# A change to a kernel

A Trainium2 kernel in raw Bass. Each change is traced through the code before it is run; then its result is given, and at the end why.

## The inputs

From the reference program:

~~~python
D_MODEL = 1024
BATCH = 1
SEQ = 512
DEPTH = 2
HEAD_DIM = 64
FOURIER_WIDTH = D_MODEL // 4
FOURIER_CH = HEAD_DIM
N_FOURIER_GROUPS = FOURIER_WIDTH // FOURIER_CH
ATTN_WIDTH = D_MODEL // 2
N_Q_HEADS = ATTN_WIDTH // HEAD_DIM
N_KV_HEADS = 2
KV_WIDTH = N_KV_HEADS * HEAD_DIM
MEM_WIDTH = D_MODEL // 4
N_MEM_HEADS = MEM_WIDTH // HEAD_DIM
N_MEM = 256
MIX_WIDTH = FOURIER_WIDTH + ATTN_WIDTH + MEM_WIDTH
IN_WIDTH = FOURIER_WIDTH + ATTN_WIDTH + 2 * KV_WIDTH + MEM_WIDTH
WINDOW = 128
BLOCK = 128
ROPE_THETA = 10000.0
D_FF = -(-8 * D_MODEL // (3 * 256)) * 256
EPS = 1e-6
NEG_INF = -1e30
D_FF_2 = 2816
NORM_EPS = 1e-6
LRU_WIDTH = 512
LRU_HEADS = 8
LRU_HEAD_DIM = LRU_WIDTH // LRU_HEADS
LRU_CONV_WIDTH = 4
LRU_C = 8.0
MLA_HEADS = 8
QK_NOPE_DIM = 64
QK_ROPE_DIM = 32
V_HEAD_DIM = 64
Q_LORA_RANK = 384
KV_LORA_RANK = 256
Q_BLOCK = 128
CONV_CH = 512
CONV_WIDTH = 31
N_BRANCH = 3
IN_A = 2 * LRU_WIDTH
IN_B = Q_LORA_RANK + KV_LORA_RANK + QK_ROPE_DIM
def setup_inputs(seed=0):
    out = dict(first_inputs(seed))
    for name, value in second_inputs(seed + 1).items():
        if name != "x":
            out[name + "_2"] = value
    return out
def setup_inputs(seed=0):
    import zlib
    import numpy as np
    out = dict(_drawn_inputs(seed))
    spreads = {}
    factors = {'sink': 8.0,
     'ffn1_norm_2': 8.0,
     'mix_norm_2': 4.463,
     'lru_conv_b_2': 2.886,
     'lru_b_gate_2': 25.369,
     'q_norm_2': 8.0,
     'kv_norm_2': 8.0,
     'conv_dw_b_2': 20.977,
     'conv_ln_g_2': 64.0,
     'conv_ln_b_2': 64.0,
     'conv_b_out_2': 47.665,
     'ffn2_norm_2': 8.0,
     'final_norm_2': 21.48,
     'b_in_2': 2.826}
    for name, (base, spread) in spreads.items():
        noise = np.random.default_rng([zlib.crc32(name.encode()), seed]).standard_normal(out[name].shape)
        drawn = base * np.exp(spread * noise) if base else spread * noise
        out[name] = __import__('jax').numpy.asarray(drawn.astype(out[name].dtype))
    for name, factor in factors.items():
        out[name] = (out[name] * factor).astype(out[name].dtype)
    return out
~~~

## The kernel

This version passes the check below. Parts that the changes do not touch are left out, as marked.

~~~python
from contextlib import ExitStack
import numpy as np
import concourse.bass as bass
from concourse import mybir
F32 = mybir.dt.float32
F32R = mybir.dt.float32r
I32 = mybir.dt.int32
ALU = mybir.AluOpType
ACT = mybir.ActivationFunctionType
P = 128
DEPTH = 2
SEQ = 512
# ... lines 13 to 18 left out
HEAD = 64
# ... lines 20 to 26 left out
MLA_HEADS = 8
QK = 96
PE_DIM = 32
# ... lines 30 to 32 left out
IN_C = IN_B + Q_RANK + KV_RANK + PE_DIM
# ... lines 34 to 43 left out
PARAM_ROWS = [
    ("g_pre_mix", 8), ("g_mem", 8), ("g_grp", 8), ("g_post_mix", 8), ("g_pre_ffn", 8),
    ("g_post_ffn", 8), ("ffn1_norm", 8), ("mix_norm", 8), ("b_a", 8), ("b_b", 5), ("b_kpe", 1),
# ... lines 47 to 52 left out
    at, columns = 0, {}
# ... lines 54 to 58 left out
    at = -(-at // P) * P
    columns["dw_w"] = (at, P)
    return columns, at // P + DEPTH
def rope_frequencies():
    half1 = HEAD // 2
    f1 = np.exp(np.float32(-np.log(10000.0)) * np.arange(half1, dtype=np.float32) * np.float32(2.0 / HEAD))
# ... lines 65 to 71 stand in the diff
    for r in range(n):
        base, j = r - r % (2 * half), r % (2 * half)
        if j < half:
            m[base + j + half, r] = -1.0
        else:
            m[base + j - half, r] = 1.0
    return m
CONSTS = {}
def constants():
    parts = []
    def add(name, a):
        wide = np.zeros((P, a.shape[1]), np.float32)
        wide[:a.shape[0]] = a
        CONSTS[name] = (sum(p.shape[1] for p in parts), a.shape[1])
        parts.append(wide)
    i = np.arange(P)
# ... lines 88 to 94 stand in the diff
    rot = rotate_half(P, HEAD // 2)
    add("rot_q", rot)
    for j in range(2):
        dup = np.zeros((P, P), np.float32)
        dup[HEAD * j + i % HEAD, i] = 1.0
        add(f"dup{j}", dup)
        add(f"rot_k{j}", dup @ rot)
    n = np.arange(HEAD)
    ang = 2 * np.pi * ((n[:, None] * n[None, :]) % HEAD) / HEAD
    for name, m in (("dft_cos", np.cos(ang) / 8.0), ("dft_sin", -np.sin(ang) / 8.0)):
        add(name, np.kron(np.eye(2), m).astype(np.float32))
    return np.ascontiguousarray(np.concatenate(parts, axis=1).astype(np.float32))
def sequence_dft():
    n = np.arange(SEQ // 2)
    k = np.concatenate([np.arange(0, SEQ, 2), np.arange(1, SEQ, 2)])
    ang = 2 * np.pi * ((n[:, None] * k[None, :]) % SEQ) / SEQ
    return np.ascontiguousarray(
        (np.stack([np.cos(ang), np.sin(ang)], axis=1) / np.sqrt(SEQ)).astype(np.float32))
class Tally:
    wrong = []
    carrier = None
    def __init__(self, eng_name):
        self.eng_name = eng_name
        self.n, self.turn, self.per_turn = {}, None, {}
        self.unit = self.split = self.group = 0
    def apart(self, eng):
        if self.turn is not None:
            eng.sem_inc(self.carrier, 1)
    def one(self, name, by=1):
        self.n[name] = self.n.get(name, 0) + by
        return by
    def now(self, name):
        value = self.n.get(name, 0)
        if self.turn is not None and self.per_turn.get(name, 0):
            value = self.turn * self.per_turn[name] + value
        return value
    def next(self, name, by=1):
        self.one(name, by)
        return self.now(name)
    def turns(self, eng, first, end, per_turn, label):
        start = dict(self.n)
        eng.sem_inc(self.carrier, 1)
        with eng.Fori(first, end) as turn:
            self.per_turn = per_turn
            self.turn = turn
# ... lines 140 to 142 left out
            yield turn
# ... lines 144 to 151 left out
            self.turn = None
# ... lines 153 to 175 left out
def two_blocks(nc, t, out):
# ... lines 177 to 185 left out
    KB = 1024
    ident = place("ident", [P, P])
    ones = place("ones", [P, P])
    rot_pe = place("rot_pe", [P, P])
# ... lines 190 to 204 left out
    cosT = place("cosT", [P, SEQ])
    sinT = place("sinT", [P, SEQ])
    X = place("X", [P, 4, SEQ])
# ... lines 208 to 224 left out
    REGION_B = top[0]
# ... lines 226 to 259 left out
        at = {"S1": 2 * slot, "S4": 2 * slot + 1, "A22": 4}[name]
# ... lines 261 to 265 left out
        at = ("S1", "S4").index(name)
# ... lines 267 to 285 left out
        at = b1[0]
        b1[0] += 4 * int(np.prod(shape[1:]))
        assert b1[0] <= top[0]
        return place(name, shape, dt, at=at)
# ... lines 290 to 317 left out
    REGION_T = b1[0]
# ... lines 319 to 326 left out
    craw = place("craw", [P, 6, SEQ], at=REGION_B + 32 * KB)
# ... lines 328 to 331 left out
    q_head = place("q_head", [P, MLA_HEADS, SEQ], at=REGION_T)
    kv_head = place("kv_head", [P, MLA_HEADS, SEQ], at=REGION_T + 16 * KB)
    v_head = place("v_head", [P, TC, MLA_HEADS * HEAD], at=REGION_T + 32 * KB)
# ... lines 335 to 339 left out
    def window_quads(q, k, v):
        quads = []
        for kv in range(2):
            for b in range(TC):
                first, end = max(b - 1, 0), min(b + 2, TC)
                rows = []
                for r in range(4):
                    half, chunk = (r // 2) * HEAD, 2 * kv + r % 2
                    rows.append((q[half:half + HEAD, chunk, b * P:(b + 1) * P],
                                 k[half:half + HEAD, kv, first * P:end * P]))
                vs = [[v[:, j, kv * HEAD:(kv + 1) * HEAD]] * 2 for j in range(first, end)]
# ... lines 351 to 354 left out
    def memory_quads(q, k, v):
        quads = []
        for pair in range(MEM_HEADS // 2):
            for c in range(2):
                rows = []
                for r in range(4):
                    half, b = (r // 2) * HEAD, 2 * c + r % 2
                    rows.append((q[half:half + HEAD, pair, b * P:(b + 1) * P], k[half:half + HEAD, pair, :]))
                vs = [[v[:, j, h * HEAD:(h + 1) * HEAD] for h in (2 * pair, 2 * pair + 1)] for j in range(MEM // P)]
# ... lines 364 to 369 left out
    with stack:
        G = [stack.enter_context(nc.psum_tensor(f"products{i}", [P, 2, SEQ], F32)) for i in range(2)]
        B4, B5, B6, B7 = (stack.enter_context(nc.psum_tensor(f"small{i}", [P, SEQ], F32)) for i in range(4))
        sems = {}
        def sem(name):
            sems[name] = stack.enter_context(nc.semaphore(name))
            return sems[name]
# ... lines 377 to 409 left out
        mem_loaded, c1_loaded, wf_zeroed, wf_loaded, dft_loaded = (
            sem(n) for n in ("mem_loaded", "c1_loaded", "wf_zeroed", "wf_loaded", "dft_loaded"))
# ... lines 412 to 417 stand in the diff
        t_ready, pt_ready, o_ready, o_used = (sem(n) for n in ("t_ready", "pt_ready", "o_ready", "o_used"))
        fill_done, fill_read = sem("fill_done"), sem("fill_read")
        gate_zeroed, gate_loaded = sem("gate_zeroed"), sem("gate_loaded")
        branch_ready = sem("branch_ready")
        bias_done, xa_ready = sem("bias_done"), sem("xa_ready")
# ... lines 423 to 436 left out
        def col(name, l, c, last=P):
            first, step = columns[name]
            return params[0:last, l * step + first + c:l * step + first + c + 1]
        row_order = (3, 2, 1, 0)
        score_banks = [B4[:], B5[:], B6[:], B7[:]]
        fill_bank, out_bank = G[0][:, 0, :], G[0][:, 1, :]
        first_columns = G[1][:, 0, 0:n_first]
# ... lines 444 to 458 left out
        def turn_bank(n):
            return G[1][:, n % 2, :]
# ... lines 461 to 465 left out
        def mla_turn_bank(h, last=False):
            return (B4, B5)[h % 2][:] if last or h >= last_heads else turn_bank(h)
        mla_out = [G[0][:, 0, :], G[0][:, 1, :]]
# ... lines 469 to 477 left out
        def token_banks(p):
            return ([G[p][:, 0, :], G[p][:, 1, :], G[1 - p][:, 0, :], G[1 - p][:, 1, :]], [B4[:], B5[:], B6[:], B7[:]])
# ... lines 480 to 482 left out
        def z_bank(pair):
            return G[pair][:, 0, 0:HALF]
        def y_bank(pair):
            return G[pair][:, 1, 0:HALF]
        def w_bank(pair):
            return (B4, B5)[pair][:, 0:HALF]
# ... lines 489 to 501 left out
        def _(sp):
# ... lines 503 to 523 left out
            def head_unit(w, l, first, heads, width, nk):
# ... lines 525 to 529 left out
                for part in (slice(0, HEAD), slice(HEAD, width)):
                    n = heads * (part.stop - part.start)
                    for k in range(nk):
                        sp.dma_start(raw[:, s, at + k * n:at + (k + 1) * n].rearrange("p (h e) -> p h e", h=heads),
                                     src[:, k, first:first + heads, part]).then_inc(raw_loaded[s], 16)
# ... lines 535 to 604 left out
        def _(pe):
# ... lines 606 to 661 left out
            def by_tokens(hi, lo, halves, before, last_stage=False):
# ... lines 663 to 690 left out
                def turn(i, t):
# ... lines 692 to 812 left out
            def latent_attention(first_heads, other_heads, later_queries):
# ... lines 814 to 820 left out
                def turn(h, blocks, last=False):
# ... lines 822 to 828 left out
                def product(pair, blocks):
# ... lines 830 to 947 left out
            for l in range(DEPTH):
# ... lines 949 to 961 left out
                beside = sums_beside()
# ... lines 963 to 970 left out
                def keys(j):
                    for bank, name in ((B4, f"dup{j}"), (B5, f"rot_k{j}")):
                        if j:
                            pe.wait_ge(rot_used, c.next("rot_used"))
                        pe.matmul(bank[:], c1[name][:], zkv[:, 0, :], start=True, stop=True).then_inc(rot_ready, 1)
# ... lines 976 to 998 left out
                def rotated_queries(first):
                    pe.wait_ge(read_out[spare], c.next(f"read_out{spare}"))
                    for i in range(2):
                        pe.matmul(G[spare][:, i, :], c1["rot_q"][:], qT[:, first + i, :],
                                  start=True, stop=True).then_inc(rot_ready, 1)
# ... lines 1004 to 1009 left out
                pe.wait_ge(rot_used, c.next("rot_used", 2))
# ... lines 1011 to 1076 left out
                def score(i):
# ... lines 1078 to 1080 left out
                    if i == 0:
                        pe.wait_ge(rope_ready, c.next("rope_ready", 4))
                    if i == TC:
                        pe.wait_ge(rope_ready, c.next("rope_ready", 2))
# ... lines 1085 to 1090 left out
                for i in range(len(quads) + 1):
                    if i <= ahead_from:
                        score(i)
                    if i:
                        qd = quads[i - 1]
                        blocks = qd["n"] // P
                        def turn(j):
# ... lines 1098 to 1101 left out
                        def product(j):
# ... lines 1103 to 1130 left out
                def before(u, n, t, k):
                    if (u, n, t) == (0, 2, 0):
                        spread_groups(mix_totals[1:2], (B5[:],))
# ... lines 1134 to 1143 left out
            for l in range(DEPTH):
# ... lines 1145 to 1155 left out
                def recurrence_gates(i):
# ... lines 1157 to 1159 left out
                    for j in range(2):
                        pe.matmul((B4, B5, B6, B7)[i % 2 * 2 + j][:], gate_w[:, i, j, :], xa[:, i, :],
# ... lines 1162 to 1170 left out
                wide_n = P + PE_DIM
                piece([(P, [(k * wide_n, a_hi[:, k, :], a_lo[:, k, :]) for k in range(DC)])])
                piece([(QK, [(k * wide_n + HEAD, a_hi[:, k, :], a_lo[:, k, :]) for k in range(DC)])])
# ... lines 1174 to 1178 left out
                piece(full_two_parts, tell=max(sum(RANKS, ())),
                      hooks={(0, 2): rank_sums, (1, 5): lambda: spread_groups(totals, (B4[:], B5[:]))})
                pe.wait_ge(al_ready, c.next("al_ready", 2))
                def heads_piece(blocks, copied=False):
# ... lines 1183 to 1186 left out
                    for b, terms in enumerate(blocks):
                        for k, (still, moving) in enumerate(terms):
                            for q, (i, j) in enumerate(((0, 0), (0, 1), (1, 0))):
                                mm = pe.matmul(G[pair][:, b, :], still[i], moving[j],
# ... lines 1191 to 1195 left out
                def head_columns(k, width, heads, part):
# ... lines 1197 to 1200 left out
                    return [w[:, s, at + heads.start * size:at + heads.stop * size] for w in (w_hi, w_lo)]
                take_unit()
                keys, values = slice(0, HEAD), slice(HEAD, P)
                for g in range(2):
                    heads_piece([[(both(3 + k, slice((2 * g + b) * P, (2 * g + b + 1) * P)),
                                   head_columns(k, P, slice(0, MLA_HEADS), values)) for k in range(2)] for b in range(2)])
# ... lines 1207 to 1238 stand in the diff
                pe.wait_ge(branch_ready, c.next("branch_ready", LC))
                def eight(at):
                    return (P, [(at + k * P, a_hi[:, k, :], a_lo[:, k, :]) for k in range(DC)])
                def four(at, width, hi, lo):
                    return (P, [(at + k * width, hi[:, k, :], lo[:, k, :]) for k in range(LC)])
                for j in range(DC // 2):
                    for b in range(2):
# ... lines 1246 to 1249 left out
                        if (j, b) == (DC // 2 - 1, 0):
                            pe.wait_ge(conv_done, c.next("conv_done"))
                            for i in range(LC):
                                mm = pe.matmul(B4[:], ones[:], conv[:, i, :], start=i == 0, stop=i == LC - 1)
                            mm.then_inc(mean_ready, 1)
                    take_unit()
                    for b in range(2):
                        piece([four(b * P, 2 * P, ya_hi, ya_lo), four(UNIT // 2 + b * P, 2 * P, yb_hi, yb_lo)])
                        if (j, b) == (DC // 2 - 1, 0):
                            sum_groups([conv_squares[0]], columns=B5[:])
# ... lines 1260 to 1284 left out
        def _(act):
# ... lines 1286 to 1318 left out
            def highs_of_x(gain, l, fresh=True):
                for i in range(DC):
# ... lines 1321 to 1323 left out
                    act.activation(a_hi[:, i, :], xT[:, i, :], ACT.Copy, scale=col(gain, l, i)).then_inc(ah_ready, 1)
            def operand_and_squares(gain, l):
                split_hi()
                for i in range(DC):
                    act.wait_ge(x_ready, c.next("x_ready"))
                    c.apart(act)
                    act.activation(a_hi[:, i, :], xT[:, i, :], ACT.Copy, scale=col(gain, l, i)).then_inc(ah_ready, 1)
# ... lines 1331 to 1338 left out
            def high_and_square(chunks, gain):
                group_read()
                c.apart(act)
                for i in chunks if gain else ():
                    c.apart(act)
                    act.activation(a_hi[:, i, :], xT[:, i, :], ACT.Copy, scale=col(*gain, i)).then_inc(ah_ready, 1)
# ... lines 1345 to 1349 left out
            def seven():
# ... lines 1351 to 1382 left out
                for i in range(N_PLAIN):
# ... lines 1384 to 1403 left out
                    else:
# ... lines 1405 to 1409 left out
                        act.activation(X[:, 2:4, :], G[p][:], ACT.Copy).then_inc(read_out[p], c.one(f"read_out{p}"))
# ... lines 1411 to 1533 left out
            def latent_attention(leave, left):
                def exponentials(i, rows):
                    for r in rows if i < MLA_HEADS else ():
                        if r == row_order[0]:
                            act.wait_ge(m_ready, c.next("m_ready"))
                        tile, at = prob_of[i][:, mla_row(r)], 4 * i + r
                        e = act.activation(tile, tile, ACT.Exp, bias=stats[:, 3, at:at + 1], scale=QK ** -0.5,
                                           accum_out=stats[:, 1, at:at + 1])
                        if r == row_order[-1]:
                            e.then_inc(e_ready, 1)
                def turned(half, n, last=False):
                    act.wait_ge(t_ready, c.next("t_ready"))
                    act.activation(mla_turned[half][:, 0:n], mla_turn_bank(2 * pair + half, last)[:, 0:n],
                                   ACT.Copy).then_inc(pt_ready, 1)
                exponentials(0, row_order)
                exponentials(1, row_order)
                for pair in range(MLA_HEADS // 2):
                    b, a = 2 * pair + 2, 2 * pair + 3
                    if 2 * pair == last_heads:
                        split_hi()
                    if pair == 0:
                        turned(0, SEQ)
                        turned(1, SEQ)
                        exponentials(b, row_order)
                    else:
                        exponentials(b, (3,))
                        turned(0, SEQ)
                        exponentials(b, (2,))
                        turned(1, SEQ)
                        exponentials(b, (1, 0))
                    turned(0, SEQ - P)
                    turned(1, SEQ - P)
                    if pair == 0:
                        left(LEFT_CHUNKS[:3])
                    else:
                        leave()
                    before_last = 2 * pair + 2 == last_heads
                    exponentials(a, (3,) if before_last else (3, 2))
                    turned(0, SEQ - P, before_last)
                    turned(1, SEQ - P, before_last)
                    exponentials(a, (2, 1, 0) if before_last else (1, 0))
                    if pair == 0:
                        left(LEFT_CHUNKS[3:])
                leave()
# ... lines 1578 to 1591 left out
            for i in range(FIRST_CHUNKS):
                act.wait_ge(turned, i + 1)
                act.activation(xT[:, i, :], (B4, B5, B6, B7)[i][:], ACT.Copy).then_inc(xt_first, 1)
# ... lines 1595 to 1597 left out
            for i in range(DC):
# ... lines 1599 to 1604 left out
                act.activation(a_hi[:, i, :], xT[:, i, :], ACT.Copy, scale=col("g_pre_mix", 0, i)).then_inc(ah_ready, 1)
            c.one("x_ready", DC)
            for l in range(DEPTH):
                if l == 0:
# ... lines 1609 to 1612 left out
                    act.activation(params[:, P:n_param_tiles * P], B4[:, 0:(n_param_tiles - 1) * P], ACT.Copy).then_inc(turn_copied, 1)
# ... lines 1614 to 1625 left out
                for i in range(DC):
                    act.activation(m_hi[:, i, :], memT[:, i, :], ACT.Copy, scale=col("g_mem", l, i)).then_inc(ah_ready, 1)
# ... lines 1628 to 1710 left out
            for l in range(DEPTH):
                ffn("ffn1_norm", l, False, between=(positions, lambda: sine(sinT, 3), lambda: sine(cosT, 0), softplus), next_gain=("mix_norm", l), early=l > 0)
                def conv_gate(j):
                    group_read()
                    c.apart(act)
                    act.activation(X[:, 3, :], X[:, 3, :], ACT.Sigmoid, bias=col("b_c", l, LC + j)).then_inc(bias_done, 1)
# ... lines 1717 to 1719 left out
                for j in range(4):
# ... lines 1721 to 1723 left out
                    for b in range(2):
                        i = 2 * j + b
                        dst = lru_in[:, i, :] if j < 2 else gelu[:, i - LC, :]
                        act.activation(dst, X[:, 2 + b, :], ACT.Identity if j < 2 else ACT.Gelu_apprx_tanh,
                                       bias=col("b_a", l, i)).then_inc(bias_done, 1)
                for i in range(LC):
                    for j, name in enumerate(("b_r", "b_i")):
                        act.wait_ge(gates_ready, c.next("gates_ready"))
                        c.apart(act)
                        act.activation(sig[:, i, j, :], (B4, B5, B6, B7)[i % 2 * 2 + j][:], ACT.Sigmoid,
                                       bias=col(name, l, i)).then_inc(sig_ready, 1)
# ... lines 1735 to 1757 left out
                for j in range(4):
# ... lines 1759 to 1765 left out
                    if j < 2:
                        for b in range(2):
                            act.activation(craw[:, 2 * j + b, :], X[:, 2 + b, :], ACT.Identity,
                                           bias=col("b_b", l, 2 * j + b)).then_inc(bias_done, 1)
                    elif j == 2:
# ... lines 1771 to 1777 stand in the diff
                    if j == 1:
                        for i in range(LC):
                            high_of_lru(i)
                        act.wait_ge(branch_ready, c.next("branch_ready", LC))
                    if j in (1, 2):
                        act.wait_ge(bias_done, c.now("bias_done"))
                        c.apart(act)
                        for i in (0, 1, 2, 3) if j == 1 else (4,):
                            act.activation(rank_squares[i], craw[:, i, :], ACT.Square).then_inc(sq_ready, 1)
                act.wait_ge(chunks_read, c.next("chunks_read"))
                for i in sum(RANKS, ()):
                    act.wait_ge(src_ready, c.next("src_ready"))
                    act.activation(a_hi[:, i, :], craw[:, i, :], ACT.Copy).then_inc(ah_ready, 1)
                act.wait_ge(piece_done, c.next("piece_done"))
                split_hi(6)
                def even_heads(tile, first):
# ... lines 1794 to 1796 left out
                    act.activation(tile[0:HEAD, first:first + 4:2, :], G[p][0:HEAD, :, :], ACT.Copy).then_inc(even_read, 1)
                def whole_piece(dst, blocks, done=None):
# ... lines 1799 to 1801 left out
                    copied = act.activation(dst, G[p][:, 0:blocks, :], ACT.Copy)
# ... lines 1803 to 1809 left out
                c.one("bias_done")
# ... lines 1811 to 1815 left out
                for u in range(2):
                    whole_piece(X[:, u:u + 1, :], 1, pe_copied)
                    even_heads(q_head, 4 * u)
# ... lines 1819 to 1821 left out
                def leave():
# ... lines 1823 to 1825 left out
                def left(chunks):
                    for chunk in chunks:
                        act.activation(a_hi[:, chunk, :], xT[:, chunk, :], ACT.Copy,
                                       scale=col("mix_norm", l, chunk)).then_inc(ah_ready, 1)
                latent_attention(leave, left)
                other_group()
                def gate(x, bias):
                    group_read()
                    c.apart(act)
                    for b in range(2):
                        g = act.activation(X[:, x + b, :], X[:, x + b, :], ACT.Sigmoid, bias=col("b_g", l, bias[b]))
# ... lines 1837 to 1854 left out
                for j in range(0, DC // 2, 2):
                    for half in range(2):
                        unit_done()
                        gate(2 * half, (2 * (j + half) + 2 * DC, 2 * (j + half) + 1 + 2 * DC))
                        if j == 0 and half == 0:
                            for i in range(LC):
                                act.wait_ge(ln_ready, c.next("ln_ready"))
                                c.apart(act)
                                act.activation(conv[:, i, :], conv[:, i, :], ACT.Silu, bias=col("ln_b", l, i),
                                               scale=col("ln_g", l, i)).then_inc(act_step, c.one("act_step"))
# ... lines 1865 to 1877 left out
        def _(dve):
            c = Tally("vector")
            def settled():
                dve.wait_ge(dve_step, c.now("dve_step"))
            def stepped(ins):
                ins.then_inc(dve_step, c.one("dve_step"))
# ... lines 1884 to 2016 left out
                def add(i, half):
                    dst = out_tok[:, i, half * SEQ:(half + 1) * SEQ]
                    dve.scalar_tensor_tensor(dst, (first, second)[half][i], scale, dst, ALU.mult, ALU.add).then_inc(
                        x_added, c.one("x_added"))
# ... lines 2021 to 2240 left out
            def ffn(gain, l, post, scale, between=None, early=False, next_gain=None, squares=True, last=False):
# ... lines 2242 to 2254 left out
                for i in range(2):
                    for j in range(2):
# ... lines 2257 to 2265 left out
                        p = group()
                        x2 = xT[:, bass.ds(i * 4 + 2 * j, 2), :]
                        taken(dve.scalar_tensor_tensor(x2, G[p][:], scale, x2, ALU.mult, ALU.add), p)
# ... lines 2269 to 2275 stand in the diff
                        n = (r + 1) * P
                        dve.wait_ge(s_ready, c.next("s_ready"))
                        c.apart(dve)
# ... lines 2279 to 2282 left out
                        if r == row_order[-1]:
                            dve.wait_ge(row_read, c.now("row_read"))
                            dve.tensor_scalar(stats[:, 3, four], stats[:, 0, four], -QK ** -0.5, None,
                                              ALU.mult).then_inc(m_ready, 1)
                def scale(h):
                    if h < MLA_HEADS:
# ... lines 2289 to 2294 left out
                            tile = prob_of[h][:, mla_row(r)]
                            scaled_row = dve.tensor_scalar(tile, tile, stats[:, 2, 4 * h + r:4 * h + r + 1], None, ALU.mult)
# ... lines 2297 to 2308 stand in the diff
                        dve.wait_ge(t_ready, c.next("t_ready", 6))
                    if 2 * pair == last_heads:
                        split_lo()
                    maxima(a, (3,))
                    gap(pair)
                    maxima(a, (2,))
                    scale(2 * pair + 2)
# ... lines 2316 to 2323 stand in the diff
                    scale(a)
                leave(pair)
# ... lines 2326 to 2334 left out
            def rope_turns(tile=X):
                two_pi = 2 * np.pi
                c1_, rest = 6.28125, two_pi - 6.28125
                c2_ = float(np.round(rest * 2 ** 19) / 2 ** 19)
                c3_ = float(np.round((rest - c2_) * 2 ** 30) / 2 ** 30)
                c4_ = float(rest - c2_ - c3_)
# ... lines 2341 to 2355 left out
            def rope_angle_of_cosine(tile=X):
# ... lines 2357 to 2359 left out
                dve.tensor_scalar(tile[:, 0, :], tile[:, 2, :], float(np.pi / 2), None, ALU.add).then_inc(angle, c.one("angle"))
# ... lines 2361 to 2406 left out
            for i in range(FIRST_CHUNKS, DC):
                dve.wait_ge(turned, i + 2)
                dve.tensor_copy(xT[:, i, :], (B4, B5, B6, B7)[i % 4][:]).then_inc(xt_copied, 1)
# ... lines 2410 to 2412 left out
            for l in range(DEPTH):
# ... lines 2414 to 2440 left out
                def keys(j):
                    dve.wait_ge(rope_ready, c.now("rope_ready"))
                    dve.wait_ge(rot_ready, c.next("rot_ready", 2))
                    dve.tensor_tensor(kT[:, j, :], B4[:], cosT[:], ALU.mult).then_inc(rot_used, c.one("rot_used"))
                    dve.tensor_tensor(X[:, 2, :], B5[:], sinT[:], ALU.mult).then_inc(rot_used, c.one("rot_used"))
                    dve.wait_ge(rot_used, c.now("rot_used"))
                    dve.tensor_tensor(kT[:, j, :], kT[:, j, :], X[:, 2, :], ALU.add).then_inc(rope_ready, c.one("rope_ready"))
                def queries(banks, first, done, between=None):
                    dve.wait_ge(rope_ready, c.now("rope_ready"))
                    dve.wait_ge(rot_ready, c.next("rot_ready", 2))
# ... lines 2451 to 2460 left out
                    for i in range(2):
                        if i and between:
                            between()
                        dve.tensor_tensor(qT[:, first + i, :], qT[:, first + i, :], X[:, 2 + i, :],
                                          ALU.add).then_inc(rope_ready, c.one("rope_ready"))
# ... lines 2466 to 2610 left out
            for l in range(DEPTH):
# ... lines 2612 to 2668 left out
                def conv_gated(j):
                    dve.wait_ge(bias_done, c.next("bias_done"))
                    stepped(dve.scalar_tensor_tensor(glu[:, j, :], X[:, 2, :], col("b_c", l, j), X[:, 3, :],
# ... lines 2672 to 2678 left out
                for j in range(4):
# ... lines 2680 to 2683 left out
                    dve.wait_ge(bias_done, c.next("bias_done", 2))
# ... lines 2685 to 2696 left out
                for j in range(4):
# ... lines 2698 to 2703 left out
                    else:
                        taken(dve.tensor_tensor(X[0:QK, 2, :], G[p][0:QK, 0, :], rs[0:QK, :], ALU.mult), p)
# ... lines 2706 to 2711 left out
                    dve.wait_ge(bias_done, c.next("bias_done", 2 if j < 2 else 1))
# ... lines 2713 to 2722 left out
                for bank, chunks, (gain, less) in zip((B4, B5), RANKS, (("kv_norm", 3), ("q_norm", 0))):
                    dve.wait_ge(sum_ready, c.next("sum_ready"))
                    for i in chunks:
                        dve.scalar_tensor_tensor(craw[:, i, :], craw[:, i, :], col(gain, l, i - less), bank[:],
# ... lines 2727 to 2733 left out
                    for i in chunks:
                        low_of(a_lo[:, i, :], craw[:, i, :], a_hi[:, i, :], "al_ready")
# ... lines 2736 to 2739 left out
                def odd_heads(tile, first):
                    piece()
                    p = group()
                    taken(dve.tensor_copy(tile[0:HEAD, first + 1:first + 4:2, :], G[p][HEAD:P, :, :]), p)
                for _ in range(2):
                    piece()
                    c.one(f"read_out{group()}")
# ... lines 2747 to 2773 stand in the diff
                    dve.wait_ge(pe_copied, c.next("pe_copied"))
                    taken(dve.memset(tiny[:, 1, :], 0.0), p)
                    odd_heads(q_head, 4 * u)
# ... lines 2777 to 2793 stand in the diff
                    if i == 1:
                        lows_of_x(4, "mix_norm", l)
                    low_of(yb_lo[:, i, :], mla_out[i % 2], yb_hi[:, i, :], "o_used")
                    if i == 0:
                        lows_of_x(2, "mix_norm", l)
                    if i == 1:
                        conv_taps(2)
# ... lines 2801 to 2812 stand in the diff
                    dve.wait_ge(mean_ready, c.next("mean_ready"))
                    dve.wait_ge(conv_done, c.now("conv_done"))
                    c.apart(dve)
                    for i in range(LC):
                        less = dve.scalar_tensor_tensor(conv[:, i, :], B4[:], -1.0 / LRU, conv[:, i, :], ALU.mult, ALU.add)
                    less.then_inc(centred, c.one("centred"))
                for j in range(DC // 2):
# ... lines 2820 to 2828 left out
                    for b in range(2):
# ... lines 2830 to 2834 left out
                        taken(dve.tensor_tensor(gates, gates, G[p][:], ALU.mult), p)
# ... lines 2836 to 2841 left out
                        if (j, b) == (DC // 2 - 1, 0):
                            group_roots(*every, columns=B5[:])
                    settled()
                for j in range(0, DC // 2, 2):
# ... lines 2846 to 2858 left out
                    for half in range(2):
# ... lines 2860 to 2864 left out
                        for b in range(2):
                            done = dve.scalar_tensor_tensor(gates[:, b, :], G[p][:, b, :], col("conv_b_out", l, two.start + b),
# ... lines 2867 to 2878 left out
                for j in range(4):
# ... lines 2880 to 2882 left out
                    taken(dve.tensor_tensor(x2, x2, G[p][:], ALU.add), p)
# ... lines 2884 to 2889 left out
        def _(pool):
# ... lines 2891 to 2909 left out
            for name, tile in (("rot_pe", rot_pe), ("causal", causal)):
# ... lines 2911 to 2916 left out
            for l in range(DEPTH):
# ... lines 2918 to 2927 left out
                for half in range(2):
                    pool.dma_start(wf[half * HEAD:(half + 1) * HEAD, :, half * HEAD:(half + 1) * HEAD],
# ... lines 2930 to 2942 left out
            for l in range(DEPTH):
# ... lines 2944 to 2950 left out
                for half in range(2):
                    for i in range(2):
                        pool.dma_start(
                            gate_w[half * HEAD:(half + 1) * HEAD, :, i, half * HEAD:(half + 1) * HEAD],
                            t["lru_w_gate_2"][bass.ds(l, 1), half::2, :, i * HEAD:(i + 1) * HEAD].rearrange("o j c e -> c (o j) e"),
# ... lines 2956 to 2964 stand in the diff
    if Tally.wrong:
        raise ValueError(sorted({w[:3] for w in Tally.wrong}))
def row_copies(t, rows, columns):
# ... lines 2968 to 2975 left out
    for name, n in counts.items():
# ... lines 2977 to 2988 left out
        for l in range(DEPTH):
# ... lines 2990 to 2993 left out
            elif name == "b_kpe":
                dst = dst[:, 0:QK]
                src = t["b_in_2"][l:l + 1, IN_C - QK:IN_C]
            elif name in ("b_r", "b_i"):
                half = HEAD * (name == "b_i")
                dst = dst.rearrange("c (t e) -> c t e", t=2)
                src = t["lru_b_gate_2"][l, :, half:half + HEAD].rearrange("(c t) e -> c t e", t=2)
# ... lines 3001 to 3011 left out
def kernel(**inputs):
# ... lines 3013 to 3016 left out
    for name in _INS:
        arrays[f"in_{name}"] = np.ascontiguousarray(inputs[name])
# ... lines 3019 to 3026 left out
~~~

## The check

Each version is built for the chip and then run in the instruction-level simulator with its race detector on. The run must end, and the outputs must be finite and agree with the reference within bounds. A version can fail by a data race, a semaphore race, a deadlock, NaN or inf, wrong values, a read of memory that it has not written, or a refusal by the build. The simulator fills memory that was never written with NaN and refuses most reads of bytes that still belong to an earlier tile. The race detector takes semaphore waits and drains, with what follows from them, as order. Queue order serves between TensorE's matmuls and transposes, except in the row-tile case below; on another engine it does not order a compute instruction's write after an earlier compute instruction's read, whatever the distance. It also counts as data races, when nothing orders them, two engines on one PSUM bank and 32-partition quadrant, reads included; two matmuls from different row tiles of one tiling mode into one bank and quadrant; and two Pool instructions in which different Q7 cores both read or both write the same 16 partitions, the cores being counted from each operand's start partition. A wait on an engine's compute instruction covers its earlier compute instructions. Most reads of SBUF or PSUM bytes last written under another tensor's name are refused, padding included.

## Change 1, to the kernel above

~~~diff
--- before.py
+++ after.py
@@ -65,7 +65,7 @@
     f2 = np.float32(10000.0) ** (-np.arange(0, PE_DIM, 2, dtype=np.float32) / np.float32(PE_DIM))
     out = np.zeros((P, 2), np.float32)
     out[:, 0] = np.tile(f1.astype(np.float32), P // half1)
-    out[:, 1] = np.tile(f2.astype(np.float32), 2 * P // PE_DIM)
+    out[:, 1] = np.tile(np.concatenate([-f2, f2]).astype(np.float32), P // PE_DIM)
     return out
 def rotate_half(n, half):
     m = np.zeros((n, n), np.float32)
@@ -88,7 +88,7 @@
     add("ident", np.eye(P, dtype=np.float32))
     causal = np.where(i[None, :] <= i[:, None], 0.0, MASKED)
     add("causal", np.concatenate([np.zeros((P, 3 * P)), causal], axis=1))
-    add("rot_pe", rotate_half(P, PE_DIM // 2))
+    add("rot_pe", np.abs(rotate_half(P, PE_DIM // 2)))
     add("freq", rope_frequencies())
     before = np.where(i[None, :] >= i[:, None], 0.0, MASKED)
     add("window", np.concatenate([before, np.zeros((P, P)), causal], axis=1))
@@ -412,6 +412,8 @@
         rot_ready, rot_used, rope_ready = sem("rot_ready"), sem("rot_used"), sem("rope_ready")
         swap_ready, swap_copied = sem("swap_ready"), sem("swap_copied")
         even_read, pe_copied = sem("even_read"), sem("pe_copied")
+        key_biased, key_swapped, q_pe_swapped = sem("key_biased"), sem("key_swapped"), sem("q_pe_swapped")
+        q_pe_turned, q_pe_landed = sem("q_pe_turned"), sem("q_pe_landed")
         four_ready, four_copied = sem("four_ready"), sem("four_copied")
         row_read, chunks_read = sem("row_read"), sem("chunks_read")
         s_ready, m_ready, e_ready, p_ready = (sem(n) for n in ("s_ready", "m_ready", "e_ready", "p_ready"))
@@ -1207,32 +1209,30 @@
                 for g in range(2):
                     heads_piece([[(head_columns(k, P, slice(4 * g + 2 * b, 4 * g + 2 * b + 2), keys), both(3 + k))
                                   for k in range(2)] for b in range(2)])
-                pe.matmul(B5[0:QK, :], rot_pe[0:QK, 0:QK], craw[0:QK, 5, :], start=True, stop=True).then_inc(rot_ready, 1)
                 pe.wait_ge(al_ready, c.next("al_ready", 3))
-                def rotated(u, beside):
-                    pe.wait_ge(pe_copied, c.next("pe_copied"))
-                    pe.matmul((B4[:], G[beside][:, 1, :])[u], rot_pe[:], X[:, u, :], start=True, stop=True).then_inc(rot_ready, 1)
+                def rotated():
+                    pe.wait_ge(pe_copied, c.next("pe_copied", 2) - 1)
+                    pe.matmul(B4[:], rot_pe[:], X[:, 0, :], start=True, stop=True).then_inc(rot_ready, 1)
                 for u in range(2):
                     take_unit()
                     if u == 0:
                         pe.wait_ge(even_read, c.next("even_read"))
-                    turned_in = c.group % 2
                     heads_piece([[(head_columns(k, QK, slice(0, 4), slice(HEAD, QK)), both(k)) for k in range(3)]],
                                 copied=u == 1)
                     pe.wait_ge(even_read, c.next("even_read"))
                     heads_piece([[(head_columns(k, QK, slice(2 * b, 2 * b + 2), keys), both(k)) for k in range(3)]
                                  for b in range(2)])
-                    rotated(u, turned_in)
+                    if u == 0:
+                        rotated()
                 def first_heads():
-                    pe.wait_ge(rot_used, c.next("rot_used", 2))
+                    pe.wait_ge(rot_used, c.next("rot_used"))
                     pe.wait_ge(rope_ready, c.next("rope_ready", MLA_HEADS // 2))
                     pe.wait_ge(keys_landed, c.next("keys_landed", 16))
                 def other_heads():
                     pe.wait_ge(even_read, c.next("even_read"))
                     all_read_out()
-                    pe.wait_ge(rot_used, c.next("rot_used"))
                 def later_queries(heads):
-                    pe.wait_ge(rope_ready, c.next("rope_ready", heads))
+                    pe.wait_ge(q_pe_landed, c.next("q_pe_landed", 16 * heads))
                 last_pair = latent_attention(first_heads, other_heads, later_queries)
                 other_group()
                 pe.wait_ge(al_ready, c.next("al_ready", len(LEFT_CHUNKS)))
@@ -1771,7 +1771,9 @@
                         act.activation(craw[:, 4, :], X[:, 2, :], ACT.Identity, bias=col("b_b", l, 4)).then_inc(bias_done, 1)
                     else:
                         act.activation(craw[0:QK, 5, :], X[0:QK, 2, :], ACT.Identity,
-                                       bias=col("b_kpe", l, 0, QK)).then_inc(bias_done, 1)
+                                       bias=col("b_kpe", l, 0, QK)).then_inc(key_biased, 1)
+                        act.wait_ge(key_biased, c.next("key_biased"))
+                        act.sem_inc(bias_done, 1)
                     if j == 0:
                         c.one("bias_done", 2 + 8 + 1)
                     c.one("bias_done", 2 if j < 2 else 1)
@@ -2269,7 +2271,7 @@
                 for p in range(2):
                     dve.wait_ge(read_out[p], c.now(f"read_out{p}"))
                 low_and_square((DC - 2, DC - 1), next_gain)
-            def latent_attention(leave, beside, gap, first_other, rest_of_other, last_queries):
+            def latent_attention(leave, beside, gap, turned_second):
                 def maxima(i, rows):
                     four = slice(4 * i, 4 * i + 4)
                     for r in rows if i < MLA_HEADS else ():
@@ -2297,12 +2299,11 @@
                         scaled_row.then_inc(p_ready, c.one("p_ready"))
                 maxima(0, row_order)
                 maxima(1, row_order)
-                first_other()
+                turned_second()
                 scale(0)
                 maxima(2, (3,))
                 scale(1)
                 maxima(2, (2, 1, 0))
-                rest_of_other()
                 for pair in range(MLA_HEADS // 2):
                     a, b = 2 * pair + 3, 2 * pair + 4
                     if pair:
@@ -2316,8 +2317,6 @@
                     maxima(a, (1, 0))
                     if pair:
                         leave(pair - 1)
-                    else:
-                        last_queries()
                     maxima(b, (3,))
                     beside(pair)
                     maxima(b, (2, 1, 0))
@@ -2747,27 +2746,30 @@
                 odd_heads(kv_head, 0)
                 odd_heads(kv_head, 4)
                 turn = slice(HEAD, QK)
-                dve.wait_ge(rot_ready, c.next("rot_ready"))
-                dve.tensor_tensor(X[turn, 2, :], B5[turn, :], sinT[turn, :], ALU.mult).then_inc(rot_used, c.one("rot_used"))
+                dve.wait_ge(key_swapped, c.next("key_swapped", 32))
+                stepped(dve.tensor_tensor(X[turn, 2, :], craw[QK:P, 5, :], sinT[QK:P, :], ALU.mult))
                 stepped(dve.tensor_tensor(craw[turn, 5, :], craw[turn, 5, :], cosT[turn, :], ALU.mult))
                 settled()
-                dve.wait_ge(rot_used, c.now("rot_used"))
                 dve.tensor_tensor(craw[turn, 5, :], craw[turn, 5, :], X[turn, 2, :], ALU.add).then_inc(
                     keys_turned, c.one("keys_turned"))
                 split_lo(6)
                 dve.wait_ge(keys_turned, c.now("keys_turned"))
-                def turned_products(u, product):
+                def turned_first():
                     dve.wait_ge(rot_ready, c.next("rot_ready"))
-                    dve.tensor_tensor(X[:, 2 - 2 * u, :], product, sinT[:], ALU.mult).then_inc(rot_used, c.one("rot_used"))
-                def turned_plain(u):
-                    stepped(dve.tensor_tensor(X[:, u, :], X[:, u, :], cosT[:], ALU.mult))
+                    dve.tensor_tensor(X[:, 2, :], B4[:], sinT[:], ALU.mult).then_inc(rot_used, c.one("rot_used"))
+                    stepped(dve.tensor_tensor(X[:, 0, :], X[:, 0, :], cosT[:], ALU.mult))
                     settled()
                     dve.wait_ge(rot_used, c.now("rot_used"))
-                def turned_queries(u, heads):
-                    for j in heads:
+                    for j in range(4):
                         rows_j = slice(j * PE_DIM, (j + 1) * PE_DIM)
-                        dve.tensor_tensor(q_head[turn, 4 * u + j, :], X[rows_j, u, :], X[rows_j, 2 - 2 * u, :],
+                        dve.tensor_tensor(q_head[turn, j, :], X[rows_j, 0, :], X[rows_j, 2, :],
                                           ALU.add).then_inc(rope_ready, c.one("rope_ready"))
+                def turned_second():
+                    dve.wait_ge(q_pe_swapped, c.next("q_pe_swapped", 16 * 8))
+                    stepped(dve.tensor_tensor(X[:, 3, :], X[:, 3, :], sinT[:], ALU.mult))
+                    stepped(dve.tensor_tensor(X[:, 1, :], X[:, 1, :], cosT[:], ALU.mult))
+                    settled()
+                    dve.tensor_tensor(X[:, 1, :], X[:, 1, :], X[:, 3, :], ALU.add).then_inc(q_pe_turned, 1)
                 def queries_out(u):
                     piece()
                     p = group()
@@ -2777,17 +2779,10 @@
                     return p
                 conv_taps(2)
                 queries_out(0)
-                turned_products(0, B4[:])
-                turned_plain(0)
-                turned_queries(0, range(4))
+                turned_first()
                 split_lo()
-                beside_turned = queries_out(1)
-                def first_other():
-                    dve.wait_ge(rope_ready, c.now("rope_ready"))
-                    turned_products(1, G[beside_turned][:, 1, :])
-                def rest_of_other():
-                    turned_plain(1)
-                    turned_queries(1, range(1))
+                queries_out(1)
+                dve.wait_ge(rope_ready, c.now("rope_ready"))
                 def leave(i):
                     if i == 0:
                         dve.wait_ge(ah_ready, c.now("ah_ready") + 4)
@@ -2801,12 +2796,9 @@
                 def gap(pair):
                     for chunk in {1: (0, 1), 2: (3,)}.get(pair, ()):
                         lows_of_x(chunk, "mix_norm", l)
-                def last_queries():
-                    turned_queries(1, range(1, 4))
-                    dve.wait_ge(rope_ready, c.now("rope_ready"))
                 def beside(pair):
                     conv_taps(MLA_TAPS[pair])
-                latent_attention(leave, beside, gap, first_other, rest_of_other, last_queries)
+                latent_attention(leave, beside, gap, turned_second)
                 other_group()
                 every = ((tuple(range(LC)),), conv_squares)
                 def centre():
@@ -2956,9 +2948,20 @@
                         ).then_inc(gate_loaded, 16)
                 c.one("piece_done", 80 - 16)
                 inverse_roots(TC, 2 * TC)
+                half = PE_DIM // 2
+                pool.wait_ge(key_biased, c.next("key_biased"))
+                for at in (0, half):
+                    pool.dma_start(craw[QK + at:QK + at + half, 5, :], craw[QK - half - at:QK - at, 5, :]).then_inc(key_swapped, 16)
                 pool.wait_ge(keys_turned, c.next("keys_turned"))
                 pool.dma_start(kv_head[HEAD:QK, :, :],
                                craw[HEAD:QK, 5, :].unsqueeze(1).broadcast_to([PE_DIM, MLA_HEADS, SEQ])).then_inc(keys_landed, 16)
+                pool.wait_ge(pe_copied, c.next("pe_copied", 2))
+                for at in range(0, P, half):
+                    other = at ^ half
+                    pool.dma_start(X[at:at + half, 3, :], X[other:other + half, 1, :]).then_inc(q_pe_swapped, 16)
+                pool.wait_ge(q_pe_turned, c.next("q_pe_turned"))
+                for j in range(4):
+                    pool.dma_start(q_head[HEAD:QK, 4 + j, :], X[j * PE_DIM:(j + 1) * PE_DIM, 1, :]).then_inc(q_pe_landed, 16)
                 inverse_roots(TC, TC)
                 token_sums()
             token_roots()
~~~

### Trace

1. The hunks, in order.
- `rope_frequencies`: column 1 becomes `[-f2, f2]` tiled 4 times.
- `constants`: `rot_pe` becomes its absolute value.
- Semaphores: `key_biased`, `key_swapped`, `q_pe_swapped`, `q_pe_turned` and `q_pe_landed` are added.
- TensorE: the key's rotation matmul into B5 and the second query rotation into `G[beside]` go. `pe_copied`, `rot_used` and `later_queries` counts change.
- ScalarE: `craw[0:QK, 5, :]` now increments `key_biased`, then a wait, then `sem_inc(bias_done, 1)`.
- VectorE: `latent_attention` takes `turned_second` in place of three hooks. Keys and second queries take their swapped copies from `craw[QK:P, 5]` and `X[:, 3]`.
- Pool: two key-swap DMAs, eight query-swap DMAs and four DMAs into `q_head[HEAD:QK, 4 + j, :]`.

2. Shapes and signs. `f2` has 16 entries, so the concatenation has 32, and `P // PE_DIM` = 4 copies fill 128 rows. In each block of 32, rows 0-15 carry a negative angle, so `sinT` is negative there and `cosT` is unchanged in value. `rotate_half(P, 16)` gives row j the value -x[j+16] and row j+16 the value x[j]. Its absolute value is a plain swap. Swap times signed sine gives -x[j+16] sin and x[j] sin, the same as before. The argument reduction in `rope_turns` is mostly left out, so its treatment of negative angles cannot be followed. Column 0, which serves the other block, is unchanged.

3. Key swap. For `at` = 0 the destination is rows 96-111 and the source is rows 80-95. For `at` = 16 it is rows 112-127 from rows 64-79. That is the swap. Rows 96-127 of `sinT` repeat the pattern of rows 64-95. The product reads two SBUF inputs that both start at partition 96, and writes `X[turn, 2, :]` at 64. The Trainium skill's VectorE page warns about inputs starting in different quadrants; these start in one. The bytes read in `craw[QK:P, 5]` are written by the DMAs under the name `craw`, and `key_swapped` is awaited at 32, the full count of both DMAs.

4. Can the key DMA run before ScalarE's write or before older uses of those bytes? Pool waits on `key_biased`, which is attached to the activation itself. ScalarE also waits on it before `act.sem_inc(bias_done, 1)`, so the sequencer increment does not run ahead of the data. One increment a layer, two waiters with their own tallies, values 1 and 2. This closes.

5. Removed key matmul. `rot_ready` now rises once a layer and VectorE waits once, in `turned_first`. `rot_used` rises once, and `first_heads` waits for one. `other_heads` no longer waits for the G product, which no longer exists. B5 was last read by the `q_norm` scaling; `pe.wait_ge(al_ready, c.next("al_ready", 3))` follows the lows made from it, so score writes to B5 stay ordered. B4 gets the query rotation after the same wait. Counts close.

6. `pe_copied`. ScalarE increments it for u = 0 and u = 1. TensorE's `c.next("pe_copied", 2) - 1` waits for 1 in layer 0 and 3 in layer 1, the first copy of that layer. Pool waits for 2 and 4. VectorE waits step by step in `queries_out`. If the left-out body of `heads_piece` used `c.now("pe_copied")` under `copied`, the tally would now be one higher; those lines are not printed, so nothing rests on it. All increments come from ScalarE in order.

7. Query swap. `at` runs over 0, 16, ..., 112, and `other = at ^ 16` gives 16, 0, 48, 32 and so on. All 128 rows of `X[:, 3, :]` are written. Eight DMAs give 128, and `c.next("q_pe_swapped", 16 * 8)` waits for exactly 128, then 256. VectorE overwrites `X[:, 1, :]` only after this, so the DMA reads are finished. Earlier ScalarE reads of `X[:, 3, :]` precede `pe_copied` on that engine. Closed on the printed accesses.

8. Can Pool and VectorE wait on each other? Pool needs `keys_turned`, which VectorE signals before the queries. It then needs the second `pe_copied`, from ScalarE after the u = 1 piece. VectorE does `maxima(0)` and `maxima(1)`, whose scores need `first_heads`, namely `rot_used`, four `rope_ready` and `keys_landed`. All of these come before `turned_second`. No cycle appears. VectorE's two products there are followed by `settled()` before the sum, and `q_pe_turned` is on the sum.

9. Landing of the second heads. Pool issues, with no wait between them, j = 0..3:
`pool.dma_start(q_head[HEAD:QK, 4 + j, :], X[j * PE_DIM:(j + 1) * PE_DIM, 1, :]).then_inc(q_pe_landed, 16)`.
They share one semaphore, which goes from 0 to 64 in layer 0. TensorE waits with `pe.wait_ge(q_pe_landed, c.next("q_pe_landed", 16 * heads))`. Which values does `heads` take? The call sites inside TensorE's `latent_attention` are left out and unchanged.

10. The replaced code gives evidence. Before, `first_heads` took 4 of the 8 `rope_ready` steps per layer, and `later_queries` took `heads` at a time. VectorE made head 4 early, by `turned_queries(1, range(1))`, and heads 5 to 7 later, by `turned_queries(1, range(1, 4))`. A parameter named `heads` beside argument-free hooks fits calls of 1 and 3, totalling 4. A single call of 4 would be safe, because 64 is the full total; the printed lines do not exclude it outright.

11. With calls of 1 and 3, the first wait is for 16 while four DMAs are in flight. Does Pool's queue order save it? The Trainium skill's DMA page says up to 16 engines finish independently, and each posts its own +1. It warns that with two DMAs in flight on one semaphore a wait can pass on the later one's early increments, and that placement on one queue gives no order. So 16 can be reached by parts of j = 0, 1, 2 and 3 before `q_head[64:96, 4, :]` has wholly landed. Under VectorE's `rope_ready` a count of 1 meant head 4; under four DMAs it does not. The failure is a wait which different increments can meet, followed by TensorE reading head 4 unordered. The second wait, at 64, would be sound.

12. Other reads after the new DMAs. Later writes to `X[:, 1]` follow TensorE's full `q_pe_landed` count. The DMA destination rows 64-95 are disjoint from the rows 0-63 written by `even_heads` and `odd_heads`. No fault here.

13. Weighing. Signs, swaps, the key path and the full-count waits hold. The outstanding fault is the partial wait on `q_pe_landed`, which a detector reports as a semaphore race at the first `later_queries` with fewer than 4 heads. The call sites are unseen, but the function's parameter and the former split of 1 and 3 heads point to such a call. The forecast is a semaphore race, with a pass remaining if all four heads are awaited at once.

Verdict before the run: it fails with a semaphore race (chance of passing: 24 in 100).

### Result

The version failed with a semaphore race.

~~~text
SemaphoreRace: PE (I-11385) waits for semaphore $186 q_pe_landed >= 16, which can be met by Pool (I-33926) (incremented it to 16) and also by Pool (I-33929) (incremented it to 64): on hardware the wait may pass after either.
~~~

## Trying a fix

Step 11 found this fault. The message confirms its first call: PE waits for `q_pe_landed >= 16`, while Pool's four DMAs carry the count to 64. The first wait of each layer must ask for the layer's full total. `key_swapped` and `q_pe_swapped` already wait for theirs.

~~~diff
--- before.py
+++ after.py
@@ -1233,5 +1233,6 @@
                     all_read_out()
                 def later_queries(heads):
-                    pe.wait_ge(q_pe_landed, c.next("q_pe_landed", 16 * heads))
+                    landed = c.next("q_pe_landed", 16 * heads)
+                    pe.wait_ge(q_pe_landed, -(-landed // 64) * 64)
                 last_pair = latent_attention(first_heads, other_heads, later_queries)
                 other_group()
~~~

Rounding up makes every wait 64 in layer 0 and 128 in layer 1, while the tally still advances by 64 a layer. All four DMAs need only `q_pe_turned`, which VectorE signals after the first two heads' maxima, so the larger wait closes no cycle. A pass is likely. The remaining risk is a hidden fault: an unprinted earlier use of the swapped rows, or the range reduction of negative angles. Chance of passing: 80 in 100.

The patched version passed the check.

The pass confirms that rounding the wait up to 64, then 128, cures the fault in the simulator; the patched version was not run on a chip. The values rest on calls that add up to 4 heads a layer, at call sites left out. Given up is an overlap: head 4 now waits for heads 5 to 7 to land. "must ask for the layer's full total" is too strong: a semaphore of its own for head 4 would also serve.

## Why change 1 failed

For a wait for at least a count of DMA increments, as here, an increment that it did not count is safe only when ordered after the wait or after the increments that it counted. Nothing orders the later landing DMAs after the first one's completion, since engines finish independently, as the DMA page of the Trainium skill states. Before the change, VectorE's `rope_ready` steps came from one engine in order.

A chip would be exposed too: TensorE could read rows of `q_head[HEAD:QK, 4, :]` before they land.

The trace in hindsight. Steps 9 to 11 decided it, and they hold. The recount holds as well: 32 for `key_swapped`, 128 then 256 for `q_pe_swapped`, 64 a layer for `q_pe_landed`.

Step 10 inferred calls of 1 and 3 from the old `range(1)` and `range(1, 4)`, since the call sites are left out. The message settles the first call; the rounding in the patched version does not depend on how the 4 heads are split. Step 12's order for later writes to `X[:, 1]` rested on left-out lines, and step 2 left the negative angles open. The patched version keeps the new sine signs, so its agreement with the reference settles those for the simulator, and its pass shows no race on `X[:, 1]` there.

To carry over. When engine increments that marked progress one by one are replaced by DMA increments on one semaphore, check that each increment that a wait does not count is ordered after the wait or after the increments that it counts. Among DMAs in flight together a partial count names no particular DMA: wait for their total, or give the part that is needed early its own semaphore.
